# A change to a kernel

A Trainium2 kernel in Tile. Each change is traced through the code before it is run; then its result is given, and at the end why.

## The inputs

From the reference program:

~~~python
D_MODEL = 1024
BATCH = 1
SEQ = 2048
DEPTH = 1
CHUNK = 64
MEM_LEN = 256
FOX_HEADS = 8
FOX_HEAD_DIM = 64
FOX_WIDTH = FOX_HEADS * FOX_HEAD_DIM
POOL_WIDTH = D_MODEL - FOX_WIDTH
POOL_WINDOWS = (2, 4, 8, 16)
POOL_GROUPS = len(POOL_WINDOWS)
POOL_GROUP_DIM = POOL_WIDTH // POOL_GROUPS
IN_COLS = 3 * FOX_WIDTH + POOL_WIDTH + FOX_HEADS
MEM_HEADS = 4
MEM_HEAD_DIM = 128
MEM_WIDTH = MEM_HEADS * MEM_HEAD_DIM
D_FF = ((-(-8 * D_MODEL // 3) + 255) // 256) * 256
Q_BLOCK = 128
EPS = 1e-6
kernel_name = "fox_pool_hybrid_encoder"
_drawn_inputs = setup_inputs
def setup_inputs(seed: int = 0) -> dict:
    key = jax.random.key(seed)
    ks = jax.random.split(key, 24)
    f32 = jnp.float32
    D = D_MODEL
    def nrm(k, shape, fan_in):
        return jax.random.normal(k, shape, f32) * (fan_in ** -0.5)
    def gain(k, shape):
        return 1.0 + 0.05 * jax.random.normal(k, shape, f32)
    return {
        "x": jax.random.normal(ks[0], (BATCH, SEQ, D), f32),
        "mem": jax.random.normal(ks[1], (BATCH, MEM_LEN, D), f32),
        "g_mix": gain(ks[2], (DEPTH, D)),
        "w_in": nrm(ks[3], (DEPTH, D, IN_COLS), D),
        "b_forget": 3.0 + 0.5 * jax.random.normal(ks[4], (DEPTH, FOX_HEADS), f32),
        "g_q_fox": gain(ks[5], (DEPTH, FOX_HEAD_DIM)),
        "g_k_fox": gain(ks[6], (DEPTH, FOX_HEAD_DIM)),
        "w_pool": nrm(ks[7], (DEPTH, POOL_GROUPS, POOL_GROUP_DIM, POOL_GROUP_DIM), POOL_GROUP_DIM),
        "pool_scale": gain(ks[8], (DEPTH, POOL_WIDTH)),
        "w_out": nrm(ks[9], (DEPTH, D, D), D),
        "g_mem_q": gain(ks[10], (DEPTH, D)),
        "g_mem_kv": gain(ks[11], (DEPTH, D)),
        "w_mem_q": nrm(ks[12], (DEPTH, D, MEM_WIDTH), D),
        "w_mem_kv": nrm(ks[13], (DEPTH, D, 2 * MEM_WIDTH), D),
        "g_q_mem": gain(ks[14], (DEPTH, MEM_HEAD_DIM)),
        "g_k_mem": gain(ks[15], (DEPTH, MEM_HEAD_DIM)),
        "w_mem_out": nrm(ks[16], (DEPTH, MEM_WIDTH, D), MEM_WIDTH),
        "g_ffn": gain(ks[17], (DEPTH, D)),
        "w_gate_up": nrm(ks[18], (DEPTH, D, 2 * D_FF), D),
        "w_down": nrm(ks[19], (DEPTH, D_FF, D), D_FF),
    }
def setup_inputs(seed=0):
    import zlib
    import numpy as np
    out = dict(_drawn_inputs(seed))
    spreads = {}
    factors = {'g_q_fox': 6.075,
     'g_k_fox': 5.966,
     'g_mem_q': 8.0,
     'g_mem_kv': 8.0,
     'g_q_mem': 8.0,
     'g_k_mem': 8.0,
     'g_ffn': 8.0}
    for name, (base, spread) in spreads.items():
        noise = np.random.default_rng([zlib.crc32(name.encode()), seed]).standard_normal(out[name].shape)
        drawn = base * np.exp(spread * noise) if base else spread * noise
        out[name] = __import__('jax').numpy.asarray(drawn.astype(out[name].dtype))
    for name, factor in factors.items():
        out[name] = (out[name] * factor).astype(out[name].dtype)
    return out
~~~

## The kernel

This version passes the check below. Parts that the changes do not touch are left out, as marked.

~~~python
from contextlib import ExitStack
import concourse.bass as bass
import concourse.tile as tile
from concourse import mybir
from concourse.masks import make_identity
from concourse._compat import with_exitstack
F32 = mybir.dt.float32
F32R = mybir.dt.float32r
AF = mybir.ActivationFunctionType
ALU = mybir.AluOpType
AX = mybir.AxisListType
PSUM = bass.MemoryType.PSUM
DRAM = bass.MemoryType.DRAM
P = 128
S = 2048
D = 1024
KD = D // P
NT = S // P
H = 8
DH = 64
FOXW = H * DH
POOLW = D - FOXW
NG = 4
MEM = 256
MH = 4
MW = MH * P
FF = 2816
NF = FF // P
EPS = 1e-6
BIG = 3.0e38
QKVF = 3 * FOXW + H
ZB = QKVF // 4
@with_exitstack
def block_kernel(ctx: ExitStack, tc: tile.TileContext, x, xT, memT, cols, rows, w_qkvf, w_p, w_pool, w_out,
                 w_mem_q, w_mem_kv, w_mem_out, w_gu, w_down, g_ffn_row, out):
    nc = tc.nc
    EN = mybir.EngineType
    in_order = lambda *more: tc.manual_schedule(engines={EN.PE, *more})
    act, dve, pool, pe, sp = nc.scalar, nc.vector, nc.gpsimd, nc.tensor, nc.sync
    def opened(stack, name, bufs=1, **kw):
# ... lines 41 to 46 stand in the diff
        (sh, sl), (mh, ml) = st, mv
        pe.matmul(ps, lhsT=sh, rhs=mh, start=first, stop=False, skip_group_check=goes_on)
        pe.matmul(ps, lhsT=sh, rhs=ml, start=False, stop=False, skip_group_check=goes_on)
        pe.matmul(ps, lhsT=sl, rhs=mh, start=False, stop=last, skip_group_check=goes_on)
    def rsqrt(outp, ms, inv_n=None):
        if inv_n is not None:
            pool.tensor_scalar(out=ms, in0=ms, scalar1=inv_n, scalar2=EPS, op0=ALU.mult, op1=ALU.add)
        else:
            pool.tensor_scalar(out=ms, in0=ms, scalar1=EPS, scalar2=None, op0=ALU.add)
        n = ms.shape[-1]
        pool.tensor_tensor(out=outp, in0=ms, in1=mhalf[:, :n], op=ALU.pow)
    cst = opened(ctx, "cst")
    dr = opened(ctx, "dr", space=DRAM)
    colt = cst.tile([P, 32], F32, name="colt")
    sp.dma_start(colt[:], cols)
    rowt = cst.tile([P, 200], F32, name="rowt")
    g_mix, g_mem_q, g_mem_kv = (colt[:, 8 * i:8 * i + 8] for i in range(3))
    pscale, gq_mem, gk_mem = colt[:, 24:28], colt[:, 28:29], colt[:, 29:30]
    gqf, gkf, bfor = rowt[:, 0:64], rowt[:, 64:128], rowt[:, 128:136]
    pinv = rowt[:, 136:200].rearrange("p (g t) -> p g t", g=NG)
    ident = cst.tile([P, P], F32, name="ident")
    make_identity(nc, ident[:])
    ones = cst.tile([P, P], F32, name="ones")
    pool.memset(ones[:], 1.0)
    gffn = cst.tile([P, KD], F32, name="gffn")
    mhalf = cst.tile([P, 16], F32, name="mhalf")
    pool.memset(mhalf[:], -0.5)
    gqs = cst.tile([P, 2, DH], F32, name="gqs")
    identr = cst.tile([P, P], F32R, name="identr")
    gqm = cst.tile([P, 1], F32, name="gqm")
    def more_constants():
        dve.tensor_copy(identr[:], ident[:])
        dve.tensor_scalar(out=gqs[:, 0, :], in0=gqf, scalar1=-(DH ** -0.5), scalar2=None, op0=ALU.mult)
        dve.tensor_copy(gqs[:, 1, :], gkf)
        dve.tensor_scalar(out=gqm[:], in0=gq_mem, scalar1=P ** -0.5, scalar2=None, op0=ALU.mult)
    rstd = cst.tile([P, NT], F32, name="rstd")
    fl = cst.tile([P, H, NT], F32, name="fl")
    qkT = [dr.tile([4, P, S], F32, name=f"qkT{n}") for n in range(2 * H // 4)]
    vd = dr.tile([H, P, NT, P], F32, name="vd")
    cd = dr.tile([P, P], F32, name="cd")
    ld = [dr.tile([P, 4], F32, name=f"ld{n}") for n in range(4 * H)]
    mkvd = dr.tile([4, P, 1024], F32, name="mkvd")
    catT = [dr.tile([FOXW, 512], F32, name=f"catT{n}") for n in range(4)]
    h1d = [dr.tile([P, D], F32, name=f"h1d{n}") for n in range(NT)]
    h2d = [dr.tile([P, D], F32, name=f"h2d{n}") for n in range(NT)]
    xTk = xT.rearrange("(k p) t -> p k t", p=P)
    B = 256
    hps = ExitStack()
    hpa = opened(hps, "hpa")
    def slab(n, pl=None, dt=F32):
        n = ("qs", "kh", "kl", "cb")[n]
        return (pl or hpa).tile([P, S], dt, tag=n, name=n, bufs=1)
    xstack, lstack = ExitStack(), ExitStack()
    zp = opened(lstack, "zp")
    xp = opened(xstack, "xp", side="right")
    class Slots:
        def __init__(self, pl, shape, name, n):
            self.pl, self.shape, self.name = pl, shape, name
            self.free = list(range(n))
        def take(self, dt):
            n = self.free.pop(0)
            return n, self.pl.tile(self.shape, dt, tag=f"{self.name}{n}", name=f"{self.name}{n}", bufs=1)
    xsl = Slots(xp, [P, 2, B], "xl", 9)
    xlow = []
    def x_load(b, src=xTk, qs=range(4)):
        while len(xlow) > 4:
            xsl.free.append(xlow.pop(0))
        tiles = []
        for q in qs:
            n, raw = xsl.take(F32)
            sp.dma_start(raw[:], src[:, 2 * q:2 * q + 2, b * B:(b + 1) * B])
            tiles.append((n, raw))
        return tiles
    def x_split(tiles, part=None, qs=range(4)):
        for q in qs:
# ... lines 122 to 124 left out
            if part is not None:
                sq = xp.tile([P, 2, B], F32, tag="xsq", name="xsq", bufs=2)[:] if q else part
                act.activation(sq, raw[:], AF.Square, scale=1.0 / 32.0)
                if q:
                    pool.tensor_tensor(out=part, in0=part, in1=sq, op=ALU.add)
            m, lo = xsl.take(F32R)
            sub_hi(lo[:], raw[:], hi[:])
            xsl.free.append(n)
            xlow.append(m)
            tiles[q] = hi, lo
    def x_part(tiles, k):
        return tuple(t_[:, k % 2] for t_ in tiles[k // 2])
    def x_parts(tiles):
        return tuple(zip(*(x_part(tiles, k) for k in range(KD))))
    def split_gain(hi, lo, raw, gain):
        act.activation(hi, raw, AF.Copy, scale=gain)
        dve.scalar_tensor_tensor(out=lo, in0=raw, scalar=gain, in1=f(hi), op0=ALU.mult, op1=ALU.subtract)
    def split(hi, lo, raw, gain=None, eng=None):
        if gain is None:
            act.copy(hi, raw)
            sub_hi(lo, raw, hi, eng)
        else:
            split_gain(hi, lo, raw, gain)
# ... lines 148 to 152 left out
    with ExitStack() as c0:
# ... lines 154 to 177 left out
        def load_kv(k):
            wk[k] = w_in_hi(k, F32)[:, :2 * MW]
            sp.dma_start(wk[k], w_mem_kv[k * P:(k + 1) * P, :])
        def split_kv(k):
            t_ = slab(k % 3, dt=F32R)
            hi, lo = t_[:, :2 * MW], t_[:, 2 * MW:]
            w_ = MW if k == 0 else 2 * MW
            for c in range(0, 2 * MW, w_):
                split(hi[:, c:c + w_], lo[:, c:c + w_], wk[k][:, c:c + w_], g_mem_kv[:, k:k + 1])
            return hi, lo
        def load_w_in(k):
            n, raw = wsl.take(F32) if k < KD - 1 else (None, slab(3))
            w_raw[k] = n, raw[:, :QKVF]
            sp.dma_start(w_raw[k][1], w_qkvf[k * P:(k + 1) * P, :])
        def split_w_in(k):
# ... lines 193 to 195 left out
            split(whi[k][:], wlo[k][:], raw, g_mix[:, k:k + 1])
            wsl.free.append(n)
# ... lines 198 to 209 left out
        for k in range(KD):
# ... lines 211 to 213 left out
            elif k < 4:
                x_split(mt, mpart[:], (k,))
            wh, wl = split_kv(k)
            if k == 0:
                act.activation(mpart[:], raw[:], AF.Square, scale=1.0 / 32.0)
# ... lines 219 to 221 left out
            for m in range(2):
                ms_ = slice(m * P, (m + 1) * P)
                for a in range(2):
                    as_ = slice(a * MW, (a + 1) * MW)
# ... lines 226 to 228 left out
            if k == 1:
                sp.dma_start(rowt[:], rows.partition_broadcast(P))
# ... lines 231 to 242 left out
        sp.dma_start(gffn[:], g_ffn_row.rearrange("(k p) -> p k", p=P))
        mks_ = [slab(n, dt=F32R)[:].rearrange("p (a c) -> p a c", a=2) for n in (2, 0)]
        mkv = [t_[:, a] for t_ in mks_ for a in range(2)]
        mkh, mkl = (t_.rearrange("p (h m) -> p h m", h=MH) for t_ in mkv[:2])
        mvh, mvl = (t_.rearrange("p (m c) -> p m c", m=2) for t_ in mkv[2:])
        mks, msk = ([zp.tile([P, MH, P], F32, tag="st", name="mks", bufs=4) for _ in range(2)] for _ in range(2))
        for m in range(2):
            act.activation(mks[m][:].rearrange("p h d -> p (h d)"), kv[m][0][:], AF.Copy, scale=mr[:, m:m + 1])
            split_gain(mvh[:, m], mvl[:, m], kv[m][1][:], mr[:, m:m + 1])
        for n in range(2, 4):
            sp.dma_start(mkvd[n], f(mkv[n]))
# ... lines 254 to 263 left out
        def mem_keys():
            for m in range(2):
                tp = tpp.tile([P, MH, P], F32, tag="tp", name="tp", bufs=3)
                for h in range(MH):
                    pe.transpose(tp[:, h], mks[m][:, h], ident[:])
                ms_ = slice(m * P, (m + 1) * P)
                split_gain(mkh[:, :, ms_], mkl[:, :, ms_], tp[:], gk_mem)
            for n in range(2):
                sp.dma_start(mkvd[n], f(mkv[n]))
        with ExitStack() as c1:
            zpp = opened(xstack, "zpp", space=PSUM)
            def project(i, j, hs, ls, ns, k_outer=False):
                zps = {n: zpp.tile([P, ZB], F32, tag="z", name="zps", bufs=4) for n in ns}
                ts = slice(j * P, (j + 1) * P)
                for k, n in ([(k, n) for k in range(KD) for n in ns] if k_outer else [(k, n) for n in ns for k in range(KD)]):
                    sl = slice(n * ZB, (n + 1) * ZB)
                    mm3(zps[n][:], (hs[k][:, ts], ls[k][:, ts]), (whi[k][:, sl], wlo[k][:, sl]), k == 0, k == KD - 1)
                return zps
            def scaled(i, zps):
                z = slab(i % 2)
                for n in zps:
                    act.activation(z[:, n * ZB:(n + 1) * ZB], zps[n][:], AF.Copy, scale=rstd[:, i:i + 1])
# ... lines 286 to 292 left out
            def normed_heads(i, z):
                vq = slab(3)
                vr = vq[:, :1024].bitcast(F32R).rearrange("p (h a d) -> p h a d", h=H, a=2)
                zv = z[:, 1024:1536].rearrange("p (h d) -> p h d", h=H)
                act.copy(vr[:, :, 0, :], zv)
                sub_hi(vr[:, :, 1, :], zv, vr[:, :, 0, :])
                sp.dma_start(vd[:, :, i, :].rearrange("h p c -> p h c"), vq[:, :1024].rearrange("p (h c) -> p h c", h=H))
# ... lines 300 to 302 left out
                act.activation(qn, z[:, :1024], AF.Square, scale=0.125)
                ms = zp.tile([P, 2 * H], F32, tag="zms", name="zms", bufs=2)
                dve.tensor_reduce(out=ms[:], in_=qf, axis=AX.X, op=ALU.add)
                rq = zp.tile([P, 2 * H], F32, tag="zrq", name="zrq", bufs=2)
                rsqrt(rq[:], ms[:])
                return z, qn, rq
            def gained_heads(z, qn, rq):
                qf = qn.rearrange("p (h d) -> p h d", d=DH)
                qa = qn.rearrange("p (a h d) -> p a h d", a=2, h=H)
                dve.tensor_tensor(out=qf, in0=z[:, :1024].rearrange("p (h d) -> p h d", d=DH),
                                  in1=rq[:].unsqueeze(2).to_broadcast([P, 2 * H, DH]), op=ALU.mult)
                dve.tensor_tensor(out=qa, in0=qa, in1=gqs[:].unsqueeze(2).to_broadcast([P, 2, H, DH]),
                                   op=ALU.mult)
            def head_parts(z, qn, rq):
                qf = qn.rearrange("p (h d) -> p h d", d=DH)
                zr = slab(2, dt=F32R)[:].rearrange("p (h a d) -> p h a d", h=2 * H, a=2)
# ... lines 319 to 324 left out
            def to_heads(i, zr, qs):
                for q in qs:
                    st = zp.tile([P, 4, P], F32, tag="st", name="st", bufs=4)
                    tp = tpp.tile([P, 4, P], F32, tag="tp", name="tp", bufs=3)
                    for e in range(4):
                        pe.transpose(tp[:, e, :].bitcast(F32R),
                                     zr[:, 4 * q + e].rearrange("p a d -> p (a d)"), identr[:])
                    act.copy(st[:], tp[:])
                    sp.dma_start(qkT[q][:, :, i * P:(i + 1) * P].rearrange("h p t -> p h t"), st[:])
# ... lines 334 to 343 left out
            def load_w_p(k):
# ... lines 345 to 350 left out
                sp.dma_start(w_raw[k], w_p[k * P:(k + 1) * P, :])
            def split_w_p(k):
                split(wph[k][:], wpl[k][:], w_raw[k], g_mix[:, k:k + 1])
            def stat_diag(b):
                diag = xp.tile([P, 2, B], F32, tag="xsq", name="diag", bufs=2)[:, 0].rearrange("p (j t) -> p j t", j=2)
                for j in range(2):
                    dve.tensor_scalar(out=diag[:, j], in0=ident[:], scalar1=rstd[:, 2 * b + j:2 * b + j + 1],
# ... lines 358 to 378 left out
            def cumulated():
                HN = H * NT
# ... lines 381 to 387 left out
                act.activation(e[:], e[:], AF.Exp)
                act.activation(e[:], e[:], AF.Ln, bias=ones[:, 0:1], scale=1.0)
                dve.tensor_tensor(out=e[:], in0=mn[:], in1=e[:], op=ALU.subtract)
                yield
                tots = pt.tile([P, H, NT], F32, name="tots")
                car = pt.tile([P, H, NT], F32, name="car")
# ... lines 394 to 405 left out
                pe.transpose(ctp[:], e[:], ident[:])
                dve.tensor_copy(mn[:], ctp[:])
                sp.dma_start(cd[:], mn[:])
# ... lines 409 to 412 left out
            for b in range(NB):
                hs, ls = x_parts(xt)
                for j in range(2):
# ... lines 416 to 418 left out
                    elif b < NPRE:
                        put_w_p(wp, b)
                        load_w_p(b)
                    elif b == NB - 1:
# ... lines 423 to 450 left out
                    elif b < NPRE:
# ... lines 452 to 468 left out
            sp.dma_start(raw_pool[:], w_pool.rearrange("g c d -> c g d"))
            x_split(xt, qs=range(2))
            wop_raw = []
            for g in range(NG):
                wop_raw.append(pt.tile([P, D], F32, tag="xr", name="wr", bufs=4))
                sp.dma_start(wop_raw[g][:], w_out[FOXW + g * P:FOXW + (g + 1) * P, :])
# ... lines 475 to 479 left out
    cdr = cd[:].rearrange("(h i) t -> h (i t)", h=H)
    def load_values(h):
        v = hp.tile([P, NT, P], F32R, tag="v", name="v", bufs=2)
        sp.dma_start(f(v[:]), vd[h])
        return v
    def load_head(h, pl, queue=sp):
        qs, kh, kl = (slab(n, pl, F32R) for n in range(3))
        cb = slab(3, pl)
# ... lines 488 to 491 left out
        queue.dma_start(cb[:], cdr[h].partition_broadcast(P))
        return qs, kh, kl, cb
    with xstack:
        def split_part(pl, raw, name):
            hi = pl.tile([P, 512], F32R, name=name + "h")
            lo = pl.tile([P, 512], F32R, name=name + "l")
            split(hi[:], lo[:], raw)
            return hi, lo
        wpool = split_part(wp2, raw_pool[:].rearrange("p a c -> p (a c)"), "wpool")
        wph2, wpl2 = (t_[:].rearrange("p (g d) -> p g d", g=NG) for t_ in wpool)
# ... lines 502 to 537 left out
        def out_pool(b, poh, pol):
            for j in range(2):
                i = 2 * b + j
                ts = slice(j * P, (j + 1) * P)
                if b < NB - 1:
                    xr = pt.tile([P, D], F32, tag="xr", name="xr", bufs=4)[:]
                    sp.dma_start(xr, x[i * P:(i + 1) * P, :])
                else:
                    xr = x_last[:, j]
                for a in range(2):
                    ps = tpp.tile([P, 512], F32, tag="tp", name="oo", bufs=3)
                    for g in range(NG):
                        mm3(ps[:], (poh[:, g, ts], pol[:, g, ts]), (wop[g, a][0][:], wop[g, a][1][:]),
                            g == 0, g == NG - 1)
                    as_ = slice(a * 512, (a + 1) * 512)
                    dve.tensor_tensor(out=xr[:, as_], in0=ps[:], in1=xr[:, as_], op=ALU.add)
                (pool if b < NB - 1 else sp).dma_start(h1d[i][:], xr)
        with in_order():
            mixed, mxs, pos, wop = {}, {}, {}, {}
            for n in range(NB + 3):
# ... lines 558 to 563 left out
                    if n + 1 < NB:
                        rbp = stat_bcast(diag)
                    project_p(hs, ls, zs, range(KD), range(2, 4))
                    if n + 1 < NB:
                        xt = x_load(n + 1)
                        x_split(xt)
                    pT = columns(n, zs, rb, pT)
                    if n + 1 < NB:
                        rb = stat_rows(rbp)
                    if n <= 3:
                        next(cum)
                if n + 1 < NB:
                    nxt = x_parts(xt)
                if n == 5:
                    head0 = load_head(0, hpa)
                if n == NB:
                    lstack.close()
                    hp = opened(hps, "hp")
                    x_last = hp.tile([P, 2, D], F32, tag="v", name="xr", bufs=2)
                    sp.dma_start(x_last[:], x[(NT - 2) * P:, :].rearrange("(j p) c -> p j c", p=P))
                    v0 = load_values(0)
                if n - 3 >= 0:
                    out_pool(n - 3, *pos.pop(n - 3))
                if 0 <= n - 2 < NB:
                    pos[n - 2] = pooled(*mxs.pop(n - 2))
                if 0 <= n - 1 < NB:
                    mxs[n - 1] = mixed_parts(mixed.pop(n - 1))
                if n == 0:
                    rb = stat_rows(stat_bcast(stat_diag(1)))
                if n + 2 < NB:
                    diag = stat_diag(n + 2)
                if n < NB:
                    mixed[n] = windows(n, pT)
                if n == 1:
                    for a in range(2):
                        for g in range(NG):
                            wop[g, a] = split_part(wq_, wop_raw[g][:, a * 512:(a + 1) * 512], f"wop{g}{a}")
    LEAD, LAG = 22, 3
    EX, X2, INV = 7, 2, 2
    BACK, SCALE = 22, 12
    SHARE = 8
    rest, last_parts = [], []
    hpb = opened(hps, "hpb")
    wof, wq, cats = {}, {}, {}
    def load_cat(i):
        c = (wdp.tile([P, NT, P], F32R, tag="wd", name="v", bufs=1) if i == 1 else
             hp.tile([P, NT, P], F32R, tag="v", name="v", bufs=2))
        cats[i] = c[:, :NG], c[:, NG:2 * NG], f(c[:, 2 * NG:3 * NG])
        sp.dma_start(cats[i][2], catT[i // 4][:, i % 4 * P:(i % 4 + 1) * P].rearrange("(k p) t -> p k t", p=P))
    def split_cat(i):
        hi, lo, raw = cats[i]
        dve.tensor_copy(hi, raw)
        sub_hi(lo, raw, hi)
    with ExitStack() as c0:
        spool = opened(c0, "spool")
        tpool = opened(c0, "tpool")
        sps = opened(c0, "sps", space=PSUM)
        tps = opened(c0, "tps", space=PSUM)
        aps = opened(c0, "aps", space=PSUM)
        due = []
        def later(n, fn):
            due.append([n, fn])
        def tick():
            for e_ in due:
                e_[0] -= 1
# ... lines 629 to 645 stand in the diff
                                   compare_op=ALU.is_ge, fill=BIG, base=q * P, channel_multiplier=1)
                mx = tpool.tile([P, 5], F32, tag="mx", name="mx", bufs=8)
                for c in range(b + 1):
                    w = min(512, n - 512 * c)
                    wn = max(256, w)
                    cs = slice(512 * c, 512 * c + w)
                    ps = sps.tile([P, 512], F32, tag="s", name="sps", bufs=3)
# ... lines 653 to 659 stand in the diff
                        if b:
# ... lines 661 to 669 stand in the diff
                    yield True
            later(EX + X2 + INV, lambda: inverse(unit))
        def inverse(unit):
            h, b = unit["u"]
            l = unit["l"]
            li = tpool.tile([P, 4], F32, tag="li", name="li", bufs=8)
            pool.tensor_tensor(out=li[:], in0=l[:, :, 0], in1=l[:, :, 1], op=ALU.add)
            dve.reciprocal(li[:], li[:])
            sp.dma_start(ld[4 * h + b], li[:])
            later(BACK, lambda: inverse_back(unit))
        def inverse_back(unit):
            h, b = unit["u"]
            unit["lb"] = lbs = tpool.tile([DH, 512], F32, tag="lbs", name="lbs", bufs=3)
            sp.dma_start(lbs[:], ld[4 * h + b].rearrange("t q -> (t q)").partition_broadcast(DH))
        def finish(unit, acc):
            h, b = unit["u"]
            fo = tpool.tile([DH, 512], F32, tag="fo", name="fo", bufs=3)
            act.copy(fo[:], acc[DH:, :])
            dve.tensor_tensor(out=fo[:], in0=acc[:DH, :], in1=fo[:], op=ALU.add)
            later(SCALE, lambda: scale(unit, fo))
        def scale(unit, fo):
            h, b = unit["u"]
            pool.tensor_tensor(out=fo[:].rearrange("p (q t) -> p q t", q=4), in0=fo[:].rearrange("p (q t) -> p q t", q=4),
                               in1=unit["lb"][:].rearrange("p (t q) -> p q t", q=4), op=ALU.mult)
            pool.dma_start(catT[b][h * DH:(h + 1) * DH, :], fo[:])
        nchunk = [0]
        def value_items(unit):
            h, b = unit["u"]
            v = unit["head"][4]
            nk = 4 * (b + 1)
            acc = aps.tile([P, 512], F32, tag="acc", name="acc", bufs=2)
            wait = []
            state = dict(n=0)
            def weighted(j, qa, ph, pl):
                for pm in (ph, pl):
                    state["n"] += 1
                    pe.matmul(acc[:, qa * P:], lhsT=v[:, j, :], rhs=pm[:, qa * P:], start=state["n"] == 1,
                              stop=state["n"] == 2 * nk)
            def step(flush=False):
                for e_ in list(wait):
                    e_[0] -= 1
                    if e_[0] < 0 or flush:
# ... lines 712 to 722 stand in the diff
                    for t_ in (ph, pl):
                        pool.memset(f(t_[:, qa * P:q0 * P]), 0.0)
                sl = slice(q0 * P, 512)
                nchunk[0] += 1
                lag = LAG
                if nchunk[0] % SHARE == 0 and 0 < j < nk - 4 and not (h == H - 1 and b >= 2):
                    lag += 2
                    pf = tpool.tile([P, 512], F32, tag="pf", name="pf", bufs=2)
                    act.copy(pf[:], tp[:])
                    pool.tensor_tensor(out=ph[:], in0=pf[:], in1=ones[:, 0:1].to_broadcast([P, 512]), op=ALU.mult)
                    sub_hi(pl[:], pf[:], ph[:], pool)
                else:
                    act.copy(ph[:, sl], tp[:, sl])
                    sub_hi(pl[:, sl], tp[:, sl], ph[:, sl])
                wait.append([lag, (j, qa, ph, pl)])
                step()
                yield True
            def drain():
                step(True)
                finish(unit, acc)
            later(2, drain)
        heads = {0: (*head0, v0)}
        units = [dict(u=(h, b)) for h in range(H) for b in range(NT // 4)]
        def halves(pl):
            t_ = [slab(n, pl, F32R) for n in range(4)]
            return [(t_[n // 4][:, n % 4 * 512:(n % 4 + 1) * 512], t_[2 + n // 4][:, n % 4 * 512:(n % 4 + 1) * 512])
                        for n in range(8)]
        def load_w_of():
            parts = halves(hpa)
            for n, (hi, lo) in enumerate(parts):
# ... lines 753 to 768 stand in the diff
                    if c < 3:
                        v = raw[:, n % 2 * 512:(n % 2 + 1) * 512]
                    else:
                        t_ = hp.tile([P, 512], F32, tag="cm", name="wqc", bufs=3)
                        sp.dma_start(t_[:], w_mem_q[n * P:(n + 1) * P, :])
                        v = t_[:]
                    job = lambda hi=hi, lo=lo, n=n, v=v: split(hi, lo, v, g_mem_q[:, n:n + 1])
                    if n < 4:
                        later(6 + 4 * n, job)
                    else:
                        (rest if c < 3 else last_parts).append(job)
        def all_scores():
            for un in units:
                h, b = un["u"]
                if b == 1 and h + 1 < H:
                    heads[h + 1] = load_head(h + 1, (hpa, hpb)[(h + 1) % 2])
                if b == 3 and h + 1 < H:
                    heads[h + 1] += (load_values(h + 1),)
                elif h + 1 == H and b == 2:
                    load_w_of()
                un["head"] = heads[h]
                yield from score_items(un)
            load_cat(0)
            later(4, lambda: split_cat(0))
            load_w_q()
        def all_values():
            for un in units:
                yield from value_items(un)
        with in_order(EN.DVE, EN.Activation):
            sg, vg = all_scores(), all_values()
            lead, more = 0, True
            while True:
                if more and lead < LEAD:
                    n = next(sg, None)
                    more = n is not None
                    lead += more
                else:
                    n = next(vg, None)
                    if n is None:
                        break
                    lead -= 1
                tick()
            while due:
                tick()
            for job in rest:
                job()
    def turn(bank, src, n, hi, lo, gain=None):
        for q in range(0, n, 4):
            tp = bank()
            for e_ in range(4):
                pe.transpose(tp[:, e_], src[:, q + e_], ident[:])
            if gain is None:
                act.copy(hi(q), tp[:])
                sub_hi(lo(q), tp[:], hi(q))
            else:
                act.activation(hi(q), tp[:], AF.Copy, scale=gain)
                dve.scalar_tensor_tensor(out=lo(q), in0=tp[:], scalar=gain, in1=f(hi(q)), op0=ALU.mult,
                                         op1=ALU.subtract)
    FT = 512
    hTd = [dr.tile([KD, P, FT], F32, name=f"hTd{n}") for n in range(S // FT)]
    actd = [[dr.tile([P, FT], F32, name=f"act{t}b{n}") for n in range(S // FT)] for t in range(NF)]
    SLABS = ("x11", "x12", "s2", "s1")
    NK = NF // 2
    wsum = [{f"t{n}": dr.tile([P, FT], F32, name=f"wt{n}k{k}") for n in range(1, 5)} for k in range(NK)]
    act_sum = [[{f"s{n}": dr.tile([P, FT], F32, name=f"as{n}k{k}p{p_}") for n in range(1, 5)} for k in range(NK)]
               for p_ in range(2)]
    late_d = {op: [dr.tile([P, FT], F32, name=f"{op}d{j}") for j in range(4)] for op in ("s3", "s4")}
    ops = {}
    def slab_op(op):
        n = SLABS.index(op)
        hi, lo = (slab(2 * (n % 2) + c, (hpa, hpb)[n // 2], F32R) for c in range(2))
        ops[op] = [(hi[:, j * FT:(j + 1) * FT], lo[:, j * FT:(j + 1) * FT]) for j in range(4)]
    def token_ops(ps_, j, raw, names, eng=dve):
        x11, x12, x21, x22 = raw
        for n, x_ in enumerate(raw):
            sp.dma_start(x_, hTd[2 * ps_ + n // 2][j + 4 * (n % 2)])
        tt = lambda o, p_, q_, op, e_=dve: e_.tensor_tensor(out=o, in0=p_, in1=q_, op=op)
        def put(nm, v):
            if nm in names:
                split(*ops[nm][j], v)
            elif nm in late_d:
                pool.dma_start(late_d[nm][j][:], v)
        put("x11", x11)
        put("x12", x12)
        put("x22", x22)
        tt(x22, x21, x22, ALU.add)
        tt(x21, x11, x21, ALU.subtract, eng)
        yield
        tt(x11, x22, x11, ALU.subtract)
        put("s2", x11)
        put("s1", x22)
        put("s3", x21)
        tt(x12, x12, x11, ALU.subtract, eng)
# ... lines 862 to 864 left out
    def turn_normed(i, q, hn, tp, st):
        for e_ in range(4):
            pe.transpose(tp[:, e_], hn[:, e_ * P:(e_ + 1) * P], ident[:])
        dve.tensor_tensor(out=st[:], in0=tp[:], in1=gffn[:, q:q + 4].unsqueeze(2).to_broadcast([P, 4, P]), op=ALU.mult)
# ... lines 869 to 873 left out
    def word_pair():
        if not places:
            places.extend(range(8))
        t_ = pair_place(places.pop(0))
        return t_[:, 0], t_[:, 1]
    def weights_raw(t, pl, tag):
        raw = pl.tile([P, KD, 2, P], F32, tag=tag, name="graw", bufs=2 if tag == "v" else 1)
        sp.dma_start(raw[:], w_gu[t].rearrange("p (k a c) -> p k a c", k=KD, a=2))
        return raw
    def weight_ops(raw):
        b = {(kh, a): raw[:, 4 * kh:4 * kh + 4, a] for kh in range(2) for a in range(2)}
        quad = lambda v: v.rearrange("p (k c) -> p k c", k=4)
        sum_ = lambda n: quad(hp.tile([P, FT], F32, tag="cm", name=n, bufs=3)[:])
        w = {}
        def put(nm, v):
            w[nm] = hi, lo = word_pair()
            split(quad(hi), quad(lo), v)
# ... lines 891 to 910 left out
    with ExitStack() as c0:
# ... lines 912 to 916 left out
        def h1t(i):
            h1 = h1p.tile([P, D], F32, tag="h1", name="h1", bufs=6)
            sp.dma_start(h1[:], h1d[i][:])
# ... lines 920 to 927 left out
        def out_fox(i, a):
            h1, (hi, lo, _) = h1s[i], cats[i]
            ps = bigp.tile([P, 512], F32, tag="mm", name="mmps", bufs=2)
            for g in range(NG):
                mm3(ps[:], (hi[:, g], lo[:, g]), wof[g, a], g == 0, g == NG - 1)
            as_ = slice(a * 512, (a + 1) * 512)
            dve.tensor_tensor(out=h1[:, as_], in0=ps[:], in1=h1[:, as_], op=ALU.add)
        def transposed(src, n, hi, lo, gain=None, tag="tp"):
            turn(lambda: bigp.tile([P, 4, P], F32, tag=tag, name="tp2", bufs=2), src, n, hi, lo, gain)
        def query(h1):
            junk = ptp.tile([P, D], F32, tag="pm", name="junk", bufs=2)
            ms = tk.tile([P, 1], F32, tag="hms", name="hms", bufs=2)
            act.activation(junk[:], h1[:], AF.Square, scale=1.0 / 32.0, accum_out=ms[:])
# ... lines 941 to 947 left out
        def query_norm(r, hTh, hTl):
            ps = bigp.tile([P, 512], F32, tag="mm", name="mmps", bufs=2)
            for k in range(KD):
                mm3(ps[:], (hTh[:, k], hTl[:, k]), wq[k], k == 0, k == KD - 1)
            mq = hp.tile([P, MH, P], F32, tag="cm", name="mq", bufs=3)
            act.activation(mq[:].rearrange("p h d -> p (h d)"), ps[:], AF.Copy, scale=r[:])
            sq = hp.tile([P, MH, P], F32, tag="cm", name="mqsq", bufs=3)
# ... lines 955 to 966 left out
        def softmax(mqh, mql, late):
# ... lines 968 to 970 left out
            ng = tk.tile([P, MH], F32, tag="ng4", name="ng4", bufs=2)
            dve.tensor_reduce(out=ng[:], in_=sc[:], axis=AX.X, op=ALU.max, negate=True)
            pm = ptp.tile([P, MH, MEM], F32, tag="pm", name="pm", bufs=2)
            l4 = tk.tile([P, MH], F32, tag="l4", name="l4", bufs=2)
            for h in range(MH):
                act.activation(pm[:, h], sc[:, h], AF.Exp, bias=ng[:, h:h + 1], scale=1.0, accum_out=l4[:, h:h + 1])
# ... lines 977 to 980 left out
        def weights_tm(pm, pTh, pTl, j):
            ts = slice(j * P, (j + 1) * P)
            transposed(pm[:].rearrange("p h (m t) -> p (h m) t", m=2), 2 * MH,
                       lambda q: pTh[:].rearrange("p h m t -> p (h m) t")[:, q:q + 4, ts],
                       lambda q: pTl[:].rearrange("p h m t -> p (h m) t")[:, q:q + 4, ts], tag="mo" if j else "tp")
        def mem_values(pTh, pTl):
            moh, mol = (pair_place(n)[:].rearrange("p a (h t) -> p (a h) t", t=B) for n in (5, 6))
            for h2 in range(2):
                mo = bigp.tile([P, 2, B], F32, tag="mo", name="mops", bufs=2)
                for e_ in range(2):
                    h = 2 * h2 + e_
                    hs_ = slice(h * P, (h + 1) * P)
# ... lines 993 to 997 left out
        def mem_out(i, h1, mo, a):
            ts = slice((i % 2) * P, (i % 2 + 1) * P)
            as_ = slice(a * 512, (a + 1) * 512)
            ps = bigp.tile([P, 512], F32, tag="mm", name="mmps", bufs=2)
            for k in range(MH):
                mm3(ps[:], (mo[0][:, k, ts], mo[1][:, k, ts]), (wm[k, a][0][:], wm[k, a][1][:]),
                    k == 0, k == MH - 1)
            dve.tensor_tensor(out=h1[:, as_], in0=ps[:], in1=h1[:, as_], op=ALU.add)
            if a == 1:
# ... lines 1007 to 1011 left out
                act.activation(hn[:], h1[:], AF.Square, scale=1.0 / 32.0, accum_out=ms[:])
                r = tk.tile([P, 1], F32, tag="fr", name="fr", bufs=2)
                rsqrt(r[:], ms[:])
                act.activation(hn[:], h1[:], AF.Copy, scale=r[:])
                hns[i] = hn
        hns = {}
        def ffn_turn(i):
            hn = hns.pop(i)
            own = h1p.tile([P, KD, P], F32, tag="h1", name="hst", bufs=6) if i == NT - 5 else None
            for q in range(0, KD, 4):
                turn_normed(i, q, hn[:, q * P:(q + 4) * P], bigp.tile([P, 4, P], F32, tag="tp", name="tp2", bufs=2),
                            own[:, q:q + 4] if own is not None else hp.tile([P, 4, P], F32, tag="cm", name="hst", bufs=3))
# ... lines 1024 to 1028 left out
        with in_order(EN.SP):
# ... lines 1030 to 1040 left out
            mkh, mkl = (t_.rearrange("p (h m) -> p h m", h=MH) for t_ in mkv[:2])
            mvh, mvl = (t_.rearrange("p (m c) -> p m c", m=2) for t_ in mkv[2:])
            wm = {}
            for n in range(NT + 1):
# ... lines 1045 to 1055 left out
                if n < 2:
                    for e_ in range(2 * n, 2 * n + 2):
                        sp.dma_start(f(mkv[e_]), mkvd[e_])
                elif n < 4:
                    for h in range(2 * n - 4, 2 * n - 2):
                        for a in range(2):
                            wm[h, a] = hi, lo = [w4.tile([P, 512], F32R, name=f"wm{h}{a}{c}") for c in "hl"]
                            raw = hp.tile([P, 512], F32, tag="cm", name="wmr", bufs=3)
                            sp.dma_start(raw[:], w_mem_out[h * P:(h + 1) * P, a * 512:(a + 1) * 512])
                            split(hi[:], lo[:], raw[:])
# ... lines 1066 to 1088 left out
                elif i < NT:
# ... lines 1090 to 1094 left out
                elif i < NT:
# ... lines 1096 to 1113 left out
    with hps, ExitStack() as c0:
        fb = opened(c0, "ffb")
        fps = opened(c0, "fps", space=PSUM)
        last_pair.append(fb)
        temp = lambda n: fb.tile([P, FT], F32, tag="t", name=n, bufs=14)[:]
        bank = lambda n: fps.tile([P, FT], F32, tag=f"bk{n}", name=f"bk{n}", bufs=1)[:]
        OPS = ("x11", "x12", "s2", "s1", "s3", "s4", "x22")
# ... lines 1121 to 1124 left out
        def load_late(op):
            late_raw[op] = [temp("xr") for _ in range(4)]
            for j in range(4):
                sp.dma_start(late_raw[op][j], hTd[1][j + 4] if op == "x22" else late_d[op][j][:])
        def put_late(op):
            for j in range(4):
                split(*ops[op][j], late_raw[op][j])
        late_raw = {}
        def late_tile(i):
            halves = [temp("h2") for _ in range(2)]
            ms = fb.tile([P, 2], F32, tag="fms", name="fms", bufs=2)
            for a, hv in enumerate(halves):
                sp.dma_start(hv, h2d[i][:, a * FT:(a + 1) * FT])
                act.activation(bank(6 + a), hv, AF.Square, scale=1.0 / 32.0, accum_out=ms[:, a:a + 1])
# ... lines 1139 to 1141 left out
            for hv in halves:
                act.activation(hv, hv, AF.Copy, scale=r[:])
# ... lines 1144 to 1159 left out
        def load_down(k):
            down_raw[k] = raw = wdp.tile([P, 4, FT], F32, tag="wd", name="wdr", bufs=1)
            for c in range(2):
                sp.dma_start(raw[:, 2 * c:2 * c + 2],
                             w_down[:, (2 * k + c) * P:(2 * k + c + 1) * P, :].rearrange("a p c -> p a c"))
        def act_sums(ps_, k, blocks, names):
            to = lambda nm: act_sum[ps_][k][nm]
            for nm in names:
                p_, q_, op = dict(s3=("a11", "a21", ALU.subtract), s1=("a21", "a22", ALU.add),
                                  s2=("s1", "a11", ALU.subtract), s4=("a12", "s2", ALU.subtract))[nm]
# ... lines 1170 to 1172 left out
        def product(ps, wop, xop, first):
            for j in range(4):
                cs = slice(j * P, (j + 1) * P)
                mm3(ps, (wop[0][:, cs], wop[1][:, cs]), ops_now[xop][j], first and j == 0, j == 3, not first)
        def gate_up(ps_, between, follow, head, turned=0):
            prev = None
            blocks = {}
            for t in range(NF + 1):
                cur = None
                if t < NF:
# ... lines 1183 to 1187 left out
                    a, b, c = (bank(3 * ((t + turned) % 2) + n) for n in range(3))
                    cur = dict(t=t, w=w, a=a, b=b)
                    product(a, w["b11"], "x11", True)
                    s1 = temp("s1")
                    act.copy(s1, a)
# ... lines 1193 to 1196 left out
                if prev:
# ... lines 1198 to 1204 left out
                    if odd:
                        act_sums(ps_, k, blocks, ("s1", "s2"))
                if cur:
                    product(c, w["b21"], "x12", True)
                    dve.tensor_tensor(out=s1, in0=c, in1=s1, op=ALU.add)
                    act.activation(s1, s1, AF.Silu)
                    cur["s1"] = s1
                else:
                    next(follow)
                if prev:
                    product(prev["b"], prev["w"]["b22"], "s4", False)
                    dve.tensor_tensor(out=prev["s2"], in0=prev["b"], in1=prev["s2"], op=ALU.add)
                    dve.tensor_tensor(out=prev["s2"], in0=prev["s2"], in1=prev["s1"], op=ALU.mult)
# ... lines 1218 to 1220 left out
                if cur:
# ... lines 1222 to 1226 left out
                    product(b, w["t1"], "s1", True)
# ... lines 1228 to 1232 left out
        def down(ps_, between):
# ... lines 1234 to 1238 left out
            products = ((ad(0, 0), wd(0, 0), X, True, "11"), (ad(0, 1), wd(0, 1), Y, True, "11"),
                        (as_("s2"), ws("t2"), X, False, "12"), (as_("s1"), ws("t1"), Y, True, "22"),
# ... lines 1241 to 1244 left out
            for n, (xs, wsrc, banks, begins, to) in enumerate(products):
                ps = [bank(m) for m in banks] if begins else held[banks]
                if begins:
                    held = {**(held if n else {}), banks: ps}
                last = n == len(products) - 1
                place = lambda j: (slice((4 * (2 * ps_ + int(to[0]) - 1) + j) * P, (4 * (2 * ps_ + int(to[0]) - 1) + j + 1) * P),
                                   slice((int(to[1]) - 1) * FT, int(to[1]) * FT))
                def part(j, k, x, w):
                    mm3(ps[j], (x[0][:, j * P:(j + 1) * P], x[1][:, j * P:(j + 1) * P]), w,
                        begins and k == 0, k == NK - 1, not begins)
                def residual(j):
                    o = temp("o")
                    rows_, cs = place(j)
                    sp.dma_start(o, h2d[rows_.start // P][:, cs])
                    return o
                def take(j, fresh):
                    o = outs[to][j]
                    dve.tensor_tensor(out=o, in0=ps[j], in1=o, op=ALU.add)
                    if not fresh or to == "21":
                        rows_, cs = place(j)
                        pool.dma_start(out[rows_, cs], o)
                fresh = to not in outs
                kept = {}
                for k in range(NK):
# ... lines 1269 to 1274 left out
                    sp.dma_start(raw[:, m], xs(k))
                    sp.dma_start(raw[:, m + 1], wsrc(k))
                    split(*x, raw[:, m])
                    split(*w, raw[:, m + 1])
# ... lines 1279 to 1294 left out
        with in_order(EN.SP):
# ... lines 1296 to 1300 left out
            for n in range(LATE):
                early[4 + 2 * n, 1] = [lambda n=n: turns.update({n: late_tile(NT - LATE + n)})]
                for a in range(2):
                    early.setdefault((5 + 2 * n + a, 1 - a), []).append(lambda n=n, a=a: turns[n](a))
            for k in range(NK):
                early.setdefault((2 * k, 1), []).append(lambda k=k: load_down(k))
                early.setdefault((2 * k + 1, 1), []).append(lambda k=k: down_sums(k))
# ... lines 1308 to 1321 left out
def _laid_out(inp):
# ... lines 1323 to 1334 left out
    rows = [a["g_q_fox"][0], a["g_k_fox"][0], a["b_forget"][0], pinv.reshape(-1)]
    arr = {
        "x": a["x"][0], "xT": a["x"][0].T, "memT": a["mem"][0].T,
        "cols": np.concatenate(cols, axis=1), "rows": np.concatenate(rows),
        "w_qkvf": np.concatenate([w_in[:, :3 * FOXW], w_in[:, 3 * FOXW + POOLW:]], axis=1),
        "w_p": w_in[:, 3 * FOXW:3 * FOXW + POOLW],
        "w_pool": a["w_pool"][0], "w_out": a["w_out"][0], "w_mem_q": a["w_mem_q"][0],
# ... lines 1342 to 1347 left out
def kernel(**inputs):
# ... lines 1349 to 1352 left out
    for name, a in _laid_out(inputs).items():
        arrays[f"in_{name}_dram"] = a
        args.append(nc.dram_tensor(f"in_{name}_dram", a.shape, mybir.dt.from_np(a.dtype), kind="ExternalInput").ap())
    args.append(nc.dram_tensor("out_0_dram", (S, D), F32, kind="ExternalOutput").ap())
# ... lines 1357 to 1360 left out
~~~

## The check

Each version is built for the chip and then run in the instruction-level simulator with its race detector on. The run must end, and the outputs must be finite and agree with the reference within bounds. A version can fail by a data race, a semaphore race, a deadlock, NaN or inf, wrong values, a read of memory that it has not written, or a refusal by the build. The simulator fills memory that was never written with NaN and refuses most reads of bytes that still belong to an earlier tile. Tile gives a tile its slot at its first write; tiles of one tag take their slots in the order in which the code first writes them, while other ready work may be reordered; a deadlock over slots is found when the kernel is built.

## Change 1, to the kernel above

~~~diff
--- before.py
+++ after.py
@@ -41,6 +41,8 @@
         return stack.enter_context(tc.tile_pool(name=name, bufs=bufs, reuse_waits="tile", **kw))
     def f(ap):
         return ap.bitcast(F32)
+    def turned(out, src):
+        pe.transpose(out.bitcast(F32R), src, identr[:])
     def sub_hi(lo, src, hi, eng=None):
         (eng or dve).tensor_tensor(out=lo, in0=src, in1=f(hi), op=ALU.subtract)
     def mm3(ps, st, mv, first, last, goes_on=False):
@@ -629,17 +631,23 @@
             for e_ in [e_ for e_ in due if e_[0] <= 0]:
                 due.remove(e_)
                 e_[1]()
+        def row_tile(b, q, g, dt):
+            n = f"s{b}q{q}g{g}"
+            w_ = min(1024, 512 * (b + 1) - 1024 * g)
+            t_ = spool.tile([P, w_ + 2], dt, tag=n, name=n, bufs=1)
+            if dt == F32R:
+                pool.memset(f(t_[:, w_:]), 0.0)
+            return t_[:, :w_]
         def score_items(unit):
             h, b = unit["u"]
             qs, kh, kl, cb, v = unit["head"]
             unit["l"] = l = tpool.tile([P, 4, 2], F32, tag="l", name="l", bufs=4)
             pool.memset(l[:], 0.0)
-            unit["rows"] = []
+            unit["exps"] = [0, 0]
             for q in range(4):
                 i = 4 * b + q
                 n = (i + 1) * P
-                s = spool.tile([P, 512 * (b + 1)], F32, tag=f"s{b}", name=f"s{b}", bufs=4)
-                unit["rows"].append(s)
+                s = [row_tile(b, q, g, F32) for g in range(b // 2 + 1)]
                 cm = hp.tile([P, 512], F32, tag="cm", name="cm", bufs=3)
                 w_ = (q + 1) * P
                 pool.affine_select(out=cm[:, :w_], in_=cb[:, 512 * b:512 * b + w_], pattern=[[-1, w_]],
@@ -653,7 +661,7 @@
                     for a, kk in enumerate((kh, kl)):
                         pe.matmul(ps[:, :wn], lhsT=qs[:, i * P:(i + 1) * P], rhs=kk[:, 512 * c:512 * c + wn],
                                   start=(a == 0), stop=(a == 1))
-                    dve.tensor_tensor_reduce(out=s[:, cs], in0=ps[:, :w], in1=(cm[:, :w] if c == b else cb[:, cs]),
+                    dve.tensor_tensor_reduce(out=s[c // 2][:, 512 * (c % 2):512 * (c % 2) + w], in0=ps[:, :w], in1=(cm[:, :w] if c == b else cb[:, cs]),
                                              scale=1.0, scalar=BIG, op0=ALU.add, op1=ALU.min, accum_out=mx[:, c:c + 1])
                     if c == b:
                         ng = mx[:, 4:5] if b else mx[:, 0:1]
@@ -661,9 +669,9 @@
                             later(3, lambda mx=mx, ng=ng: dve.tensor_reduce(out=ng, in_=mx[:, :b + 1], axis=AX.X,
                                                                              op=ALU.min))
                         def expo(s=s, l=l, q=q, ng=ng, n=n, g=0):
-                            w2 = min(1024, n - 1024 * g)
-                            sl = slice(1024 * g, 1024 * g + w2)
-                            act.activation(s[:, sl], s[:, sl], AF.Exp, bias=ng, scale=-1.0, accum_out=l[:, q, g:g + 1])
+                            v_ = s[g][:, :min(1024, n - 1024 * g)]
+                            act.activation(v_, v_, AF.Exp, bias=ng, scale=-1.0, accum_out=l[:, q, g:g + 1])
+                            unit["exps"][g] += 1
                         later(EX, expo)
                         if n > 1024:
                             later(EX + X2, lambda expo=expo: expo(g=1))
@@ -712,11 +720,14 @@
                         wait.remove(e_)
                         weighted(*e_[1])
             for j in range(nk):
+                if j % 8 == 0:
+                    assert unit["exps"][j // 8] == 4
+                    rows = [row_tile(b, q, j // 8, F32R) for q in range(4)]
                 q0 = max(0, j - 4 * b)
                 qa = min(q0, 2)
                 tp = tps.tile([P, 512], F32, tag="tp", name="tp", bufs=3)
                 for q in range(q0, 4):
-                    pe.transpose(tp[:, q * P:(q + 1) * P], unit["rows"][q][:, j * P:(j + 1) * P], ident[:])
+                    turned(tp[:, q * P:(q + 1) * P], rows[q][:, j % 8 * P:(j % 8 + 1) * P])
                 ph = tpool.tile([P, 512], F32R, tag="ph", name="ph", bufs=5)
                 pl = tpool.tile([P, 512], F32R, tag="pl", name="pl", bufs=5)
                 if qa < q0:
@@ -753,16 +764,16 @@
                 wof[n // 2, n % 2] = hi, lo
                 def load(n=n, hi=hi, lo=lo):
                     g, a = n // 2, n % 2
-                    raw = spool.tile([P, 512], F32, tag="s0", name="wofr", bufs=4)
-                    sp.dma_start(raw[:], w_out[g * P:(g + 1) * P, a * 512:(a + 1) * 512])
-                    later(14, lambda: split(hi, lo, raw[:], eng=pool))
+                    raw = row_tile(0, n % 4, 0, F32)
+                    sp.dma_start(raw, w_out[g * P:(g + 1) * P, a * 512:(a + 1) * 512])
+                    later(14, lambda: split(hi, lo, raw, eng=pool))
                 later(14 + 4 * n, load)
         def load_w_q():
             parts = halves(hpb)
             for c in range(4):
                 if c < 3:
-                    raw = spool.tile([P, 1024], F32, tag="s1", name="wqr", bufs=4)
-                    sp.dma_start(raw[:].rearrange("p (k c) -> p k c", k=2),
+                    raw = row_tile(1, c, 0, F32)
+                    sp.dma_start(raw.rearrange("p (k c) -> p k c", k=2),
                                  w_mem_q[c * 2 * P:(c + 1) * 2 * P, :].rearrange("(k p) c -> p k c", p=P))
                 for n in range(2 * c, 2 * c + 2):
                     wq[n] = hi, lo = parts[n]
~~~

### Trace

1. The hunks in order.
- A new helper `turned(out, src)` issues a PE transpose in F32R with `identr`.
- A new helper `row_tile(b, q, g, dt)` draws from `spool` under tag `s{b}q{q}g{g}` with bufs=1. It has two extra columns, and for F32R it memsets those two.
- `unit["rows"]` becomes the counter list `unit["exps"]`. Each row is now one or two F32 tiles of up to 1024 columns.
- The `tensor_tensor_reduce` output is indexed as `s[c // 2]`, at columns 512*(c%2).
- `expo` works on `s[g]` and counts.
- `value_items` at j%8==0 asserts a count of 4 and takes four new F32R tiles of the same tags. The transposes read those.
- `load_w_of` stages through `row_tile(0, n % 4, 0, F32)`, and `load_w_q` through `row_tile(1, c, 0, F32)`.

2. Name and operand check. `turned` is also a parameter of `gate_up`, but that is local there and hides nothing in `value_items`. `identr` is written by `more_constants`, and `to_heads` already transposes F32R with it into a bitcast F32 PSUM tile. The operand form is the same: F32R source, F32R identity, F32 bank seen as F32R. Nothing is illegal there on the printed lines.

3. Indices. For b=3 and c=3, `s[1][:, 512:512+w]` lies in a tile of 1026 columns. For b=2 and c=2, `s[1][:, 0:w]` lies in min(1024, 1536-1024)=512 columns. For b=0, g is 0 only. In `expo`, g=1 runs where n > 1024; at b=2, q=0, n = 9*128 = 1152, so all four q count. Reading at j=8 uses columns 0:128 of g=1, and j=15 uses 896:1024. The indices hold. Growth is 24 tiles with two extra columns each, which is small.

4. Does the assert hold? A unit gives 4(b+1) score items and 4(b+1) value items, one tick per loop trip, with scores 22 ahead. The tightest case is the last unit, value index 304, last score 319. Score 319 registers the g=0 exponential with 7. The ticks follow score 319, value 298, the empty trip of `sg`, then values 299, 300, 301 and 302. The seventh tick runs `expo` before value 304. For g=1 it is 9 ticks, needed only at value 312. The counts are 4 in both cases.

5. How do the exponentials reach the transposes? `expo` writes the F32 tile. `rows = [row_tile(b, q, j // 8, F32R) ...]` is a new tile in the same single slot. Its only write is `pool.memset(f(t_[:, w_:]), 0.0)`, 2 columns. Columns 0:w_ are read by `turned` but no instruction writes them under the new tile. Those bytes still belong to the F32 tile, so the simulator would refuse the read at the first value item. This fault needs the simulator to be reached.

6. The scheme also needs nothing to take the slot between the F32 tile and its F32R successor. For score tiles of the next head, units with the same b lie 40 items apart. Score start(h,b)+40 is issued with values near start(h,b)+18, and a unit has at most 16 items. The F32R tile always comes before the next head's F32 tile, so that order is right.

7. Now `load_w_q`. It runs when scores end at item 320, with values from about 299 left. Unit (7,1) has values 284 to 291, so the `s1q*g0` F32R tiles have already been taken and read. That order is right too.

8. Now `load_w_of`, called as `h + 1 == H and b == 2` starts. Unit (7,0) starts at item 7*40 = 280, (7,1) at 284 and (7,2) at 292. Score 292 is issued after 293-22 = 271 values, indices 0 to 270. The tick of that trip is tick 1; value 271 has tick 2, value 272 tick 4, and value 280 would have tick 20. `later(14 + 4 * n, load)` fires n=0 at tick 14, after value 277, and n=1 at tick 18, after value 279. Value 280, where unit (7,0) takes its F32R tiles, comes after both.

9. So tag `s0q0g0` has this code order of first writes: the F32 scores of (7,0), the w_out raw tile by `sp.dma_start(raw, w_out[...])`, then the F32R tile by memset. The same holds for `s0q1g0`. The F32 tile's last accessor is `expo`, long issued, so the raw load may take the slot and overwrite exponentials not yet transposed. In the earlier code the transposes were accessors of the F32 tile itself and held the slot until they had read it.

10. Who must finish before the F32R memset? It must wait for raw's release, which depends on `split(hi, lo, raw, eng=pool)`. That split is registered at 14 more ticks: tick 28 for n=0. It contains `act.copy(hi, raw)` on ScalarE.
- Value 280 is issued before tick 20: `turned(tp..., rows[0]...)`, then `act.copy(ph[:, sl], tp[:, sl])`, since j=0 fails `0 < j`.
- The block runs under `in_order(EN.DVE, EN.Activation)` with PE included, so ScalarE keeps code order.
- The cycle is: the F32R memset waits for `act.copy(hi, raw)`. That copy stands behind `act.copy(ph, tp)` on ScalarE, which waits for the transpose, which waits for the memset.

11. Can any reordering loosen it? Pool and SP are free to reorder, but every link is a slot order in one tag, a data dependence or the fixed ScalarE order. bufs=1 gives no second slot. Load n=2 fires at tick 22, after value 280, so only q=0 and q=1 are caught; one is enough.

12. Weighing. The slot cycle in step 10 is present on every schedule and is met while the kernel is built and slots are assigned. The foreign-bytes read of step 5 would be met only in the simulator, after a build. The overwritten exponentials of step 9 would come later still. The forecast is a deadlock over slots at tag `s0q0g0`, in unit (7,0), with the read of another tile's bytes as the second candidate.

Verdict before the run: it deadlocks (chance of passing: 3 in 100).

### Result

The version failed with a data race.

~~~text
RaceCondition: Single-core race (core 0)
READ(s0q0g0_11495) without proper synchronization with prior op WRITE(s0q0g0_11447) that updates DMAHW0_49 to 640, but this READ only waited on DMAHW0_49 >= 624. The prior op is SDMA packets on HWDGE queue of SP (qSPDynamicHW) engines 0,1,2,3,4,5,6,7,8,9,10,11,12,13,14,15 (#312 on engine 0).
Prior Instruction I-11448 :  SP DMACopy wait:S[Activation_49]>=829 out=[dt.float32@s0q0g0_11447_set:[[514, 128], [1, 512]]] in=[dt.float32@in_w_out_dram_set:[[1024, 128], [1, 512]]] queue=qSPDynamicHW mode=Copy oob_is_err=True cce_op=AluOpType.bypass single_packet=False ant_dge_precooked=True  update:S[DMAHW0_49]+=16
Current Instruction I-11504 :  PE Matmult wait:S[DVE_49]>=1128 out=[dt.float32r@tp_11503_set:[[512, 128], [1, 128]]] in=[dt.float32r@identr_74_set:[[128, 128], [1, 128]], dt.float32r@s0q0g0_11495_set:[[514, 128], [1, 128]]] start_tensor_calc=True stop_tensor_calc=True is_transpose=True tile_size=(128, 128) tile_position=(0, 0) 
~~~

## Trying a fix

Steps 8 and 9 found it: tile 11447 is the `w_out` staging tile, 11495 the F32R tile of unit (7,0). The transpose knows DMAHW0_49 only to 624, the load ends at 640. `later(14 + 4 * n, load)` must fire after that unit's reads.

~~~diff
--- before.py
+++ after.py
@@ -768,5 +768,5 @@
                     sp.dma_start(raw, w_out[g * P:(g + 1) * P, a * 512:(a + 1) * 512])
                     later(14, lambda: split(hi, lo, raw, eng=pool))
-                later(14 + 4 * n, load)
+                later(28 + 4 * n, load)
         def load_w_q():
             parts = halves(hpb)
~~~

Value 280 has tick 20 and value 283 tick 26, so loads from tick 28 follow every read of unit (7,0), and nothing takes F32R tiles of those tags afterwards. The split of load 0 at tick 42 still precedes load 4 at tick 44; the last split at tick 70 is drained by `while due`. No space is added. The remaining risk is the unwritten-column read of step 5, which earlier units apparently survived, and the short exponential lead in unit (7,3). Chance of passing: 77 in 100.

The patched version failed with a data race.

~~~text
RaceCondition: Single-core race (core 0)
READ(s3q3g0_11975) without proper synchronization with prior op WRITE(s3q3g0_11801) which is Activation instruction #902, but this READ is only synchronized with Activation instructions through #899.
Prior Instruction I-11953 : ACT Activation out=[dt.float32@s3q3g0_11801_set:[[1026, 128], [1, 1024]], dt.float32@l_11541_set+6:[[8, 128], [1, 1]]] in=[dt.float32@s3q3g0_11801_set:[[1026, 128], [1, 1024]], dt.float32@mx_11807_set+4:[[5, 128], [1, 1]], -1, 0] func=ActivationFunctionType.Exp  update:S[Activation_49]++1
Current Instruction I-11981 :  PE Matmult out=[dt.float32r@tp_11977_set+384:[[512, 128], [1, 128]]] in=[dt.float32r@identr_74_set:[[128, 128], [1, 128]], dt.float32r@s3q3g0_11975_set:[[1026, 128], [1, 128]]] start_tensor_calc=True stop_tensor_calc=True is_transpose=True tile_size=(128, 128) tile_position=(0, 0)  update:S[PE_49]+=6
~~~

### A second try, on top of the first

The first fault is gone; one that it hid now shows: the F32R transpose of row 3 in unit (7,3), value 304, reads `s3q3g0` before Activation #902, its exponential. PE knows Activation only through #899. The F32R tile's sole write is the memset of two pad columns, which no transpose reads, so no data dependence leads from `expo` to the transposes. By the order of slots in `tp`, with bufs=3, value 304 learns of ScalarE up to value 301's copy; `expo` is issued in the seventh tick, after value 302. In mid-run the score lead hid this. The repair must order PE behind the exponentials. Each writes its sum into `unit["l"]`, so a PE matmul that reads `l` at `j % 8 == 0` waits for all four, for either half, in every unit.

~~~diff
--- before.py
+++ after.py
@@ -727,4 +727,6 @@
                 qa = min(q0, 2)
                 tp = tps.tile([P, 512], F32, tag="tp", name="tp", bufs=3)
+                if j % 8 == 0:
+                    pe.matmul(tp[:, :8], lhsT=ident[:], rhs=unit["l"][:].rearrange("p q g -> p (q g)"), start=True, stop=True)
                 for q in range(q0, 4):
                     turned(tp[:, q * P:(q + 1) * P], rows[q][:, j % 8 * P:(j % 8 + 1) * P])
~~~

The matmul reads what the exponentials wrote, and PE keeps code order, so the transposes follow them. At j = 0 and 8, `q0` is 0, so the four transposes overwrite all of `tp`. `l` is fully written by its memset and stays finite. Its four buffers suffice: value 8 of a unit comes about ten scores before the fourth next unit begins. Risks are the plain F32 matmul form and another unordered pair later on. Chance of passing: 79 in 100.

The patched version passed the check.

With both patches the version passes; it was not run on a chip. The run of the first patch no longer reported the staging race; the new matmul was run only together with that delay. In the first try, tick 70 comes after value 311, so the last split runs in the main loop and not in `while due`. In the second try, the message reports a missing wait; it does not say that the read came before Activation #902. It cures the second race with slightly more order than needed: all four rows share one wait, and at j = 0 any second-half exponential already issued is waited for too. The loads of `load_w_of` and `load_w_q` into row tiles come after the reads of their tags in the code only by tick distance; placed so, the first on each tag waits for the slot that the transposes hold.

## Why change 1 failed

An order between engines holds only where waits carry it, directly or through other waits, and Tile makes its waits from tracked accesses and slots. Here a read through a new name of columns written only under an older one has no such edge of its own, neither to staging loads nor to `expo`. Before the change both uses were of the same F32 tile: its transposes held the slot and followed its writer. On a chip the first race could deliver `w_out` or a mixture, the second possibly raw scores.

The trace in hindsight. Steps 8 and 9 held the first fault, but step 12 ranked it last. Step 10 went wrong at "which waits for the memset": the memset writes two pad columns that no transpose reads, so no data dependence makes the transpose wait for it. Step 11 took every link for firm, and step 12 put the cycle on every schedule. The program was built and ran, so that cycle did not exist; how the builder released `raw` is not shown, so the memset's own wait is not judged here.

Step 5 is false in its outcome: the patched version still reads columns 0:w_ under the F32R name, and the simulator does not refuse it. What the step should have yielded is that this read has no tracked writer, which is the second fault. Step 4 counted the ticks rightly, but a count of 4 shows only that the exponentials come earlier in the code. It does not make PE wait for ScalarE, and the tightest case it named, value 304, is where the second run failed.

To carry over. When a change reads a slot's old bytes through a new tile of the same tag, list every other user of that tag by tick, staging loads included, and let none come between the old write and the last such read. For each such read, find the wait that leads to the real writer, directly or through other waits: the new tile's own small write to other columns gives none, and an earlier place in the code is not a wait between engines.
